# Cross-attention keys computed token-major with the same routine as the values, then transposed on the tensor engine; new step order for the Q/K/V phase

A Trainium2 kernel in Tile, reviewed for correctness before it was run.

## The reference

~~~python
import math
import jax, jax.numpy as jnp
from jax import lax
import numpy as np
D_MODEL = 1024
BATCH = 1
SEQ = 1024
DEPTH = 1
N_MEM = 256
EPS = 1e-6
S5_WIDTH = D_MODEL // 2
S5_GROUP = 16
S5_GROUPS = S5_WIDTH // S5_GROUP
S5_STATE = 64
DT_MIN = 1e-3
DT_MAX = 1e-1
M_WIDTH = D_MODEL // 2
M_HEADS = 4
M_HEAD_DIM = M_WIDTH // M_HEADS
M_CONV = 4
M_CHUNK = 128
X_HEADS = 4
X_HEAD_DIM = D_MODEL // X_HEADS
D_FF = ((8 * D_MODEL // 3 + 255) // 256) * 256
FFN_CONV = 3
IN_WIDTHS = (S5_WIDTH, M_WIDTH, M_WIDTH, M_WIDTH, M_WIDTH, M_HEADS, M_HEADS, 2 * D_MODEL)
IN_WIDTH = sum(IN_WIDTHS)
kernel_name = "hybrid_s5_mlstm_gated_xattn_convffn"
def _rmsnorm(x, g):
    xf = x.astype(jnp.float32)
    y = xf * lax.rsqrt(jnp.mean(xf * xf, axis=-1, keepdims=True) + EPS)
    return (y * g.astype(jnp.float32)).astype(x.dtype)
def _causal_dwconv(x, w, b):
    K, C = w.shape
    y = lax.conv_general_dilated(
        x, w[:, None, :].astype(x.dtype), window_strides=(1,), padding=[(K - 1, 0)],
        dimension_numbers=('NWC', 'WIO', 'NWC'), feature_group_count=C)
    return y + b.astype(x.dtype)
def _s5(u, lam_re, lam_im, b_re, b_im, c_re, c_im, d, log_dt, w_glu, b_glu):
    Bsz, L, _ = u.shape
    f32 = jnp.float32
    lam = lax.complex(lam_re.astype(f32), lam_im.astype(f32))
    dt = jnp.exp(log_dt.astype(f32))[:, None]
    a_bar = jnp.exp(lam * dt)
    b_mat = lax.complex(b_re.astype(f32), b_im.astype(f32))
    b_bar = ((a_bar - 1.0) / lam)[..., None] * b_mat
    ug = u.astype(f32).reshape(Bsz, L, S5_GROUPS, S5_GROUP)
    bu = jnp.einsum('blgh,gph->blgp', ug.astype(jnp.complex64), b_bar)
    a_seq = jnp.broadcast_to(a_bar, bu.shape)
    def combine(left, right):
        a_l, s_l = left
        a_r, s_r = right
        return a_r * a_l, a_r * s_l + s_r
    _, states = lax.associative_scan(combine, (a_seq, bu), axis=1)
    c_mat = lax.complex(c_re.astype(f32), c_im.astype(f32))
    y = jnp.einsum('blgp,ghp->blgh', states, c_mat).real + d.astype(f32) * ug
    y = jax.nn.gelu(y.reshape(Bsz, L, S5_WIDTH))
    y = y * jax.nn.sigmoid(y @ w_glu.astype(f32) + b_glu.astype(f32))
    return y.astype(u.dtype)
def _mlstm(q_in, k_in, v_in, o_in, i_pre, f_pre, conv_w, conv_b, b_i, b_f, norm_g):
    Bsz, L, _ = v_in.shape
    H, Dh, Lc = M_HEADS, M_HEAD_DIM, M_CHUNK
    NC = L // Lc
    f32 = jnp.float32
    qk = jax.nn.silu(_causal_dwconv(jnp.concatenate([q_in, k_in], axis=-1), conv_w, conv_b))
    q_raw, k_raw = jnp.split(qk, 2, axis=-1)
    def heads(t):
        return t.astype(f32).reshape(Bsz, NC, Lc, H, Dh).transpose(0, 3, 1, 2, 4)
    def gate(t, b):
        return (t.astype(f32) + b.astype(f32)).reshape(Bsz, NC, Lc, H).transpose(0, 3, 1, 2)
    q = heads(q_raw)
    k = heads(k_raw) * (Dh ** -0.5)
    v = heads(v_in)
    ig = gate(i_pre, b_i)
    logf = jax.nn.log_sigmoid(gate(f_pre, b_f))
    bcum = jnp.cumsum(logf, axis=-1)
    g_chunk = bcum[..., -1]
    a_end = g_chunk[..., None] - bcum + ig
    m_loc = jnp.max(a_end, axis=-1)
    def step(carry, xs):
        C, n, m = carry
        k_c, v_c, a_c, g_c, ml_c = xs
        m_new = jnp.maximum(g_c + m, ml_c)
        decay = jnp.exp(g_c + m - m_new)
        w = jnp.exp(a_c - m_new[..., None])
        C_new = decay[..., None, None] * C + jnp.einsum('bhs,bhsk,bhsv->bhkv', w, k_c, v_c)
        n_new = decay[..., None] * n + jnp.einsum('bhs,bhsk->bhk', w, k_c)
        return (C_new, n_new, m_new), (C, n, m)
    init = (jnp.zeros((Bsz, H, Dh, Dh), f32), jnp.zeros((Bsz, H, Dh), f32), jnp.zeros((Bsz, H), f32))
    xs = (k.transpose(2, 0, 1, 3, 4), v.transpose(2, 0, 1, 3, 4), a_end.transpose(2, 0, 1, 3),
          g_chunk.transpose(2, 0, 1), m_loc.transpose(2, 0, 1))
    _, (C_prev, n_prev, m_prev) = lax.scan(step, init, xs)
    C_prev = C_prev.transpose(1, 2, 0, 3, 4)
    n_prev = n_prev.transpose(1, 2, 0, 3)
    m_prev = m_prev.transpose(1, 2, 0)
    inter = bcum + m_prev[..., None]
    causal = jnp.tril(jnp.ones((Lc, Lc), dtype=bool))
    dlog = bcum[..., :, None] - bcum[..., None, :] + ig[..., None, :]
    dlog = jnp.where(causal, dlog, -jnp.inf)
    m_t = jnp.maximum(inter, jnp.max(dlog, axis=-1))
    s = jnp.einsum('bhctd,bhcsd->bhcts', q, k) * jnp.exp(dlog - m_t[..., None])
    inter_w = jnp.exp(inter - m_t)
    num = (inter_w[..., None] * jnp.einsum('bhctk,bhckv->bhctv', q, C_prev)
           + jnp.einsum('bhcts,bhcsv->bhctv', s, v))
    den = inter_w * jnp.einsum('bhctk,bhck->bhct', q, n_prev) + jnp.sum(s, axis=-1)
    h = num / jnp.maximum(jnp.abs(den), jnp.exp(-m_t))[..., None]
    h = h.transpose(0, 2, 3, 1, 4).reshape(Bsz, L, H, Dh)
    h = jax.nn.sigmoid(o_in.astype(f32)).reshape(Bsz, L, H, Dh) * h
    h = h * lax.rsqrt(jnp.mean(h * h, axis=-1, keepdims=True) + EPS)
    h = h * norm_g.astype(f32).reshape(H, Dh)
    return h.reshape(Bsz, L, M_WIDTH).astype(v_in.dtype)
def _cross_attn(h, mem_n, wq, wkv, wo):
    Bsz, L, _ = h.shape
    M = mem_n.shape[1]
    q = (h @ wq).reshape(Bsz, L, X_HEADS, X_HEAD_DIM)
    k, v = jnp.split(mem_n @ wkv, 2, axis=-1)
    k = k.reshape(Bsz, M, X_HEADS, X_HEAD_DIM)
    v = v.reshape(Bsz, M, X_HEADS, X_HEAD_DIM)
    s = jnp.einsum('blhd,bmhd->bhlm', q, k).astype(jnp.float32) * (X_HEAD_DIM ** -0.5)
    p = jax.nn.softmax(s, axis=-1).astype(h.dtype)
    o = jnp.einsum('bhlm,bmhd->blhd', p, v).reshape(Bsz, L, D_MODEL)
    return o @ wo
def _conv_ffn(h, w_up, conv_w, conv_b, w_down):
    u = _causal_dwconv(h @ w_up, conv_w, conv_b)
    a, b = jnp.split(u, 2, axis=-1)
    return (jax.nn.gelu(a) * b) @ w_down
def setup_inputs(seed: int = 0) -> dict:
    key = jax.random.key(seed)
    ks = iter(jax.random.split(key, 40))
    f32 = jnp.float32
    def nrm(shape, scale):
        return jax.random.normal(next(ks), shape, f32) * scale
    def gain(shape):
        return 1.0 + nrm(shape, 0.02)
    L_, G, P, Hs = DEPTH, S5_GROUPS, S5_STATE, S5_GROUP
    lam_im_base = jnp.pi * jnp.arange(P, dtype=f32)
    f_bias_base = jnp.linspace(3.0, 6.0, M_HEADS, dtype=f32)
    return {
        "x": nrm((BATCH, SEQ, D_MODEL), 1.0),
        "mem": nrm((BATCH, N_MEM, D_MODEL), 1.0),
        "mix_norm_g": gain((L_, D_MODEL)),
        "w_in": nrm((L_, D_MODEL, IN_WIDTH), D_MODEL ** -0.5),
        "s5_lam_re": -0.5 + nrm((L_, G, P), 0.01),
        "s5_lam_im": lam_im_base + nrm((L_, G, P), 0.01),
        "s5_b_re": nrm((L_, G, P, Hs), (2 * Hs) ** -0.5),
        "s5_b_im": nrm((L_, G, P, Hs), (2 * Hs) ** -0.5),
        "s5_c_re": nrm((L_, G, Hs, P), (2 * P) ** -0.5),
        "s5_c_im": nrm((L_, G, Hs, P), (2 * P) ** -0.5),
        "s5_d": nrm((L_, G, Hs), 1.0),
        "s5_log_dt": jax.random.uniform(next(ks), (L_, G), f32, math.log(DT_MIN), math.log(DT_MAX)),
        "s5_w_glu": nrm((L_, S5_WIDTH, S5_WIDTH), S5_WIDTH ** -0.5),
        "s5_b_glu": nrm((L_, S5_WIDTH), 0.01),
        "m_conv_w": nrm((L_, M_CONV, 2 * M_WIDTH), M_CONV ** -0.5),
        "m_conv_b": nrm((L_, 2 * M_WIDTH), 0.01),
        "m_b_i": nrm((L_, M_HEADS), 0.1),
        "m_b_f": f_bias_base + nrm((L_, M_HEADS), 0.1),
        "m_norm_g": gain((L_, M_WIDTH)),
        "w_br_s5": nrm((L_, S5_WIDTH, D_MODEL), S5_WIDTH ** -0.5),
        "w_br_m": nrm((L_, M_WIDTH, D_MODEL), M_WIDTH ** -0.5),
        "b_gate": nrm((L_, 2 * D_MODEL), 0.01),
        "w_out": nrm((L_, D_MODEL, D_MODEL), D_MODEL ** -0.5),
        "x_norm_g": gain((L_, D_MODEL)),
        "mem_norm_g": gain((L_, D_MODEL)),
        "x_wq": nrm((L_, D_MODEL, D_MODEL), D_MODEL ** -0.5),
        "x_wkv": nrm((L_, D_MODEL, 2 * D_MODEL), D_MODEL ** -0.5),
        "x_wo": nrm((L_, D_MODEL, D_MODEL), D_MODEL ** -0.5),
        "f_norm_g": gain((L_, D_MODEL)),
        "f_w_up": nrm((L_, D_MODEL, 2 * D_FF), D_MODEL ** -0.5),
        "f_conv_w": nrm((L_, FFN_CONV, 2 * D_FF), FFN_CONV ** -0.5),
        "f_conv_b": nrm((L_, 2 * D_FF), 0.01),
        "f_w_down": nrm((L_, D_FF, D_MODEL), D_FF ** -0.5),
        "final_norm_g": gain((D_MODEL,)),
    }
def reference(x, mem, mix_norm_g, w_in, s5_lam_re, s5_lam_im, s5_b_re, s5_b_im, s5_c_re, s5_c_im,
              s5_d, s5_log_dt, s5_w_glu, s5_b_glu, m_conv_w, m_conv_b, m_b_i, m_b_f, m_norm_g,
              w_br_s5, w_br_m, b_gate, w_out, x_norm_g, mem_norm_g, x_wq, x_wkv, x_wo,
              f_norm_g, f_w_up, f_conv_w, f_conv_b, f_w_down, final_norm_g):
    split_points = [sum(IN_WIDTHS[:i + 1]) for i in range(len(IN_WIDTHS) - 1)]
    for l in range(DEPTH):
        h = _rmsnorm(x, mix_norm_g[l])
        proj = h @ w_in[l]
        u_s5, q_in, k_in, v_in, o_in, i_pre, f_pre, gate_pre = jnp.split(proj, split_points, axis=-1)
        y_s5 = _s5(u_s5, s5_lam_re[l], s5_lam_im[l], s5_b_re[l], s5_b_im[l], s5_c_re[l], s5_c_im[l],
                   s5_d[l], s5_log_dt[l], s5_w_glu[l], s5_b_glu[l])
        y_m = _mlstm(q_in, k_in, v_in, o_in, i_pre, f_pre, m_conv_w[l], m_conv_b[l],
                     m_b_i[l], m_b_f[l], m_norm_g[l])
        gates = jax.nn.sigmoid((gate_pre + b_gate[l]).astype(jnp.float32)).astype(x.dtype)
        g_s5, g_m = jnp.split(gates, 2, axis=-1)
        merged = g_s5 * (y_s5 @ w_br_s5[l]) + g_m * (y_m @ w_br_m[l])
        x = x + merged @ w_out[l]
        h = _rmsnorm(x, x_norm_g[l])
        x = x + _cross_attn(h, _rmsnorm(mem, mem_norm_g[l]), x_wq[l], x_wkv[l], x_wo[l])
        h = _rmsnorm(x, f_norm_g[l])
        x = x + _conv_ffn(h, f_w_up[l], f_conv_w[l], f_conv_b[l], f_w_down[l])
    return _rmsnorm(x, final_norm_g)
_drawn_inputs = setup_inputs
def setup_inputs(seed=0):
    import zlib
    import numpy as np
    out = dict(_drawn_inputs(seed))
    spreads = {}
    factors = {'mix_norm_g': 2.811,
     's5_lam_re': 64.0,
     's5_lam_im': 40.056,
     's5_b_re': 57.272,
     's5_b_im': 57.056,
     's5_c_re': 56.304,
     's5_c_im': 57.576,
     's5_log_dt': 41.408,
     's5_b_glu': 8.0,
     'm_conv_b': 8.0,
     'm_b_i': 64.0,
     'm_norm_g': 5.616,
     'b_gate': 8.0,
     'x_norm_g': 8.0,
     'mem_norm_g': 8.0,
     'f_norm_g': 3.845,
     'f_conv_b': 8.0,
     'final_norm_g': 8.072}
    for name, (base, spread) in spreads.items():
        noise = np.random.default_rng([zlib.crc32(name.encode()), seed]).standard_normal(out[name].shape)
        drawn = base * np.exp(spread * noise) if base else spread * noise
        out[name] = __import__('jax').numpy.asarray(drawn.astype(out[name].dtype))
    for name, factor in factors.items():
        out[name] = (out[name] * factor).astype(out[name].dtype)
    return out
~~~

## The kernel before

This version passed the check below.

Parts that the change does not touch are left out, as marked.

~~~python
from contextlib import ExitStack
import functools
import math
import concourse.bass as bass
import concourse.tile as tile
from concourse import mybir
from concourse._compat import with_exitstack
from concourse.masks import make_identity
F32 = mybir.dt.float32
F32R = mybir.dt.float32r
I32 = mybir.dt.int32
AF = mybir.ActivationFunctionType
ALU = mybir.AluOpType
AX = mybir.AxisListType
PSUM = bass.MemoryType.PSUM
DRAM = bass.MemoryType.DRAM
P = 128
T = 1024
D = 1024
KD = D // P
NCH = T // P
EPS = 1e-6
MAGIC = 12582912.0
LOG2E = 1.4426950408889634
LN2_HI = 0.693359375
LN2_LO = -2.12194440e-4
INV2PI = 0.15915494309189535
DFF = 2816
NF = DFF // P
NH = 4
GROUPS = 32
CHG = 16
STATES = 64
BLK = 8
NBLK = T // BLK
PAIRS = GROUPS // 2
QP = 4
NS = 24
NV = 4
NR = 4
NZ = 6
NY = 18
NWARM = 8
ORDER = (
    "p0 r0 v0 p1 v1 g0 p2 r1 j0 m0 j1 m1 j2 m2 p3 s0 j3 m3 s1 s3 s2 y0 a0 a1 r2 a2 a3 r3 a4 y1 "
    "y2 y3 a5 a6 a7 "
).split()
QKV = (
    "k0 v0 q2 k1 v1 q3 k2 v2 k3 q4 v3 k4 v4 q5 k5 v5 v6 k6 v7 q6 k7 a0 a1 q7 "
).split()
COLS = {}
_at = 0
for _name, _n in (
    ("mix_g", 8), ("x_g", 8), ("f_g", 8), ("fin_g", 8), ("mem_g", 8), ("b_gate", 16),
    ("s5_d", 16), ("b_glu", 4), ("m_g", 4), ("mcw", 32), ("mcb", 8), ("fcw", 132), ("fcb", 44),
    ("lam_re", 16), ("lam_im", 16), ("log_dt", 16), ("b_i", 1), ("b_f", 1),
):
    COLS[_name] = (_at, _n)
    _at += _n
NCOLS = _at
def _f32r(v):
    import numpy as np
    b = np.float32(v).view(np.uint32).astype(np.int64)
    b = (b + 0x800) & ~0xFFF
    return float(np.uint32(b).view(np.float32))
TC1 = _f32r(INV2PI)
TC2 = _f32r(INV2PI - TC1)
TC3 = INV2PI - TC1 - TC2
@with_exitstack
def hybrid_layer(ctx: ExitStack, tc: tile.TileContext, a):
    nc = tc.nc
    cp = ctx.enter_context(tc.tile_pool(name="cp", bufs=1))
    sp = ctx.enter_context(tc.tile_pool(name="sp", bufs=1))
    wp = ctx.enter_context(tc.tile_pool(name="wp", bufs=2))
    sm = ctx.enter_context(tc.tile_pool(name="sm", bufs=1))
    pm = ctx.enter_context(tc.tile_pool(name="pm", bufs=1, space=PSUM))
    dr = ctx.enter_context(tc.tile_pool(name="dr", bufs=1, space=DRAM))
    seq = [0]
    def nm(s):
        seq[0] += 1
        return f"{s}_{seq[0]}"
    def S(dt=F32, shape=(P, T)):
        return sp.tile(list(shape), dt, tag="S", bufs=NS, name=nm("S"))
    def R(dt=F32):
        return sp.tile([P, T], dt, tag="R", bufs=NR, name=nm("R"))
    def Z(dt=F32):
        return sp.tile([P, T], dt, tag="Z", bufs=NZ, name=nm("Z"))
    def Y(dt=F32):
        return Yw(dt)[:, :512]
    def Yw(dt=F32):
        return sp.tile([P, 520], dt, tag="Y", bufs=NY, name=nm("Y"))
    def VV(dt=F32):
        return sp.tile([P, 1032], dt, tag="VV", bufs=NV, name=nm("VV"))
    def psM():
        return pm.tile([P, T], F32, tag="M", bufs=2, name=nm("M"))
    def psA():
        return pm.tile([P, 512], F32, tag="A", bufs=4, name=nm("A"))
    def small(shape, tag, bufs=1, dt=F32):
        return sm.tile(list(shape), dt, tag=tag, bufs=bufs, name=nm(tag))
    V, A, G, PE = nc.vector, nc.scalar, nc.gpsimd, nc.tensor
    cols = cp.tile([P, NCOLS], F32, name="cols")
# ... lines 102 to 106 left out
    ident = cp.tile([P, P], F32, name="ident")
    make_identity(nc, ident)
    ones = cp.tile([P, 1], F32, name="ones")
    G.memset(ones, 1.0)
    mask = cp.tile([P, P], F32, name="mask")
# ... lines 112 to 114 left out
    ctab = cp.tile([P, NBLK], F32, name="ctab")
    G.iota(ctab, pattern=[[1, NBLK]], base=0, channel_multiplier=0,
           allow_small_or_imprecise_dtypes=True)
    delta = cp.tile([P, CHG], F32, name="delta")
    V.tensor_tensor(out=delta[0:32], in0=ident[0:32, 0:CHG], in1=ident[0:32, CHG : 2 * CHG], op=ALU.add)
    halfpi = cp.tile([P, 1], F32, name="halfpi")
    V.memset(halfpi, math.pi / 2)
    mhalf = cp.tile([P, 8], F32, name="mhalf")
    V.memset(mhalf, -0.5)
    warm = cp.tile([P, P], F32, name="warm")
    V.memset(warm, 0.0)
    pw_ = psA()
    for _ in range(NWARM):
        PE.matmul(pw_[:, :P], warm, warm, start=True, stop=True)
    class Halves:
        def __init__(self, tiles):
            self.tiles = tiles
        def __getitem__(self, key):
            w = key[1]
            i = w.start // 512
            return self.tiles[i][:, w.start - 512 * i : w.stop - 512 * i]
    def split(hi, lo, src, lo_eng=None):
        A.copy(out=hi, in_=src)
        (lo_eng or V).tensor_tensor(out=lo, in0=src, in1=hi.bitcast(F32), op=ALU.subtract)
    wcount = [0]
    low = [V, V]
    def load_w(src, shape, alloc=None):
        fw = shape[0] * shape[1]
        raw = wp.tile([P, T], F32, tag="WR", name=nm("WR"))[:, :fw]
        nc.sync.dma_start(out=raw.rearrange("p (k n) -> p k n", k=shape[0]), in_=src)
        if alloc is None:
            hi = wp.tile([P, T], F32R, tag="WH", name=nm("WH"))[:, :fw]
            lo = wp.tile([P, T], F32R, tag="WL", name=nm("WL"))[:, :fw]
        else:
            hi, lo = alloc(F32R)[:, :fw], alloc(F32R)[:, :fw]
        wcount[0] += 1
        split(hi, lo, raw, low[wcount[0] % 2])
        return (hi.rearrange("p (k n) -> p k n", k=shape[0]),
                lo.rearrange("p (k n) -> p k n", k=shape[0]))
    def gemm_part(ps, wk, xh, xl, width, first, last):
        wh, wl = wk
        spans = [(s, min(s + 512, width)) for s in range(0, width, 512)]
        for lhsT, rhs, is_first, is_last in ((wh, xh, True, False), (wh, xl, False, False), (wl, xh, False, True)):
            for s, e in spans:
                PE.matmul(ps[:, s:e], lhsT, rhs[:, s:e], start=first and is_first, stop=last and is_last)
    def ntile(src, xs, nk=KD, width=T):
        wh, wl = load_w(src, (nk, P))
        ps = psM()
        for k in range(nk):
            gemm_part(ps, (wh[:, k, :], wl[:, k, :]), xs[k][0], xs[k][1], width, k == 0, k == nk - 1)
        return ps
    def rstd_col(sq, n, out, more=(), alloc=None):
# ... lines 167 to 175 left out
        else:
            ps = (alloc or psA)()
            for j in range(ntt):
                PE.matmul(ps[:, j : j + 1], sq[j // 4][:, (j % 4) * P : (j % 4) * P + P], ones[:, 0:1], start=True, stop=True)
            V.tensor_scalar(out=t[:, :ntt], in0=ps[:, :ntt], scalar1=1.0 / n, scalar2=EPS, op0=ALU.mult, op1=ALU.add)
        G.tensor_tensor(out=out, in0=t[:, :ntt], in1=mhalf[:, :ntt], op=ALU.pow)
    def bcast_col(cvec, halves):
        for i, ps in enumerate(halves):
            for j in range(4):
                PE.matmul(ps[:, j * P : (j + 1) * P], cvec[:, 4 * i + j : 4 * i + j + 1].broadcast_to([P, P]),
                          ident, start=True, stop=True)
    def rstd_bc(rcol, out):
        h = [psA(), psA()]
        bcast_col(rcol, h)
        for i in range(2):
            A.copy(out=out[:, 512 * i : 512 * i + 512], in_=h[i])
    def sq_acc(acc, x, first):
        if first:
# ... lines 194 to 198 left out
    def scaled_split(x, g, hi, lo):
        A.activation(out=hi, in_=x, func=AF.Copy, scale=g)
        V.scalar_tensor_tensor(out=lo, in0=x, scalar=g, in1=hi.bitcast(F32), op0=ALU.mult, op1=ALU.subtract)
        return hi, lo
    v_tiles = [VV() for _ in range(4)]
    vt4 = [v.rearrange("p (c h d) -> p c h d", c=2, h=NH) for v in v_tiles]
    for v in vt4:
# ... lines 206 to 211 left out
    for k in range(KD):
        wh, wl = load_w(a["w_u"][k].unsqueeze(1), (1, 384))
        xr = R()
        xh, xl = S(F32R), S(F32R)
        hx.append((xh, xl))
        halves = [slice(0, 512), slice(512, T)]
        parts = [halves] if k else [[halves[0]], [halves[1]]]
        for p_ in parts:
            w = slice(p_[0].start, p_[-1].stop)
            nc.sync.dma_start(out=xr[:, w], in_=a["xT"][k][:, w])
            scaled_split(xr[:, w], col("mix_g", k), xh[:, w], xl[:, w])
        for i in range(2):
            sq_acc(sqs[i], xr[:, halves[i]], k == 0)
        for p_ in parts:
            for w_, x_, f, l in ((wh, xh, True, False), (wh, xl, False, False), (wl, xh, False, True)):
                for j in range(3):
                    for h in p_:
                        PE.matmul(pus[j][h.start // 512], w_[:, 0, j * P : (j + 1) * P], x_[:, h],
                                  start=k == 0 and f, stop=k == KD - 1 and l)
    r1 = cp.tile([P, 8], F32, name="r1")
    rb = R()
    Ud = dr.tile([GROUPS, CHG, BLK * NBLK], F32, name="Ud")
    Yd = dr.tile([4, P, T], F32, name="Yd")
    Kd = dr.tile([GROUPS, CHG, 7 * CHG + P], F32, name="Kd")
# ... lines 236 to 284 left out
    BC = S()
# ... lines 286 to 372 left out
    def qv(t):
        return t.rearrange("p (q c) -> p q c", q=QP)
    def q4(t):
        return t.rearrange("p (q j h) -> p q j h", q=QP, j=BLK)
    def s5_params(qi):
# ... lines 378 to 426 left out
    def s5_run(qi, abt, es):
# ... lines 428 to 465 left out
        L = NBLK - 1
# ... lines 467 to 494 left out
    KG = ((0, 3), (3, 6), (6, 8))
    def v_half(half):
        wv = []
        for k0, k1 in KG:
            n_ = (k1 - k0) * 260
            raw = wp.tile([P, T], F32, tag="WR", name=nm("WR"))[:, :n_]
# ... lines 501 to 519 left out
    Rd = dr.tile([2, 32, P], F32, name="Rd")
    DSC = P ** -0.5
# ... lines 522 to 598 left out
    def mlstm_head(h, qt, kt, so):
# ... lines 600 to 614 left out
        for i in range(2):
            pt = psA()
            for c in range(4):
                PE.transpose(pt[:, c * P : (c + 1) * P], kt[:, (4 * i + c) * P : (4 * i + c + 1) * P], ident)
            V.tensor_tensor(out=qv(kw[i]), in0=qv(pt),
                            in1=gcol[:, 2, 8 * h + 4 * i : 8 * h + 4 * i + 4].unsqueeze(2).broadcast_to([P, 4, P]), op=ALU.mult)
        def ch(t, c):
            return t[c // 4][:, (c % 4) * P : (c % 4) * P + P]
        def cst(c):
            return Cs[c // 4][:, c % 4, :]
        for c0 in range(0, NCH - 1, 3):
            pc = psA()
            cr = range(c0, min(c0 + 3, NCH - 1))
            for c in cr:
                PE.matmul(pc[:, (c - c0) * 129 : (c - c0 + 1) * 129], ch(kw, c), vone(c, h), start=True, stop=True)
            for c in cr:
                pcc = pc[:, (c - c0) * 129 : (c - c0 + 1) * 129]
# ... lines 632 to 636 left out
        for i in range(2):
            pq = psA()
            for c in range(4 * i, 4 * i + 4):
                cs_ = slice(c * P, c * P + P)
                PE.matmul(pq[:, (c % 4) * P : (c % 4) * P + P], kt[:, cs_], qt[:, cs_], start=True, stop=True)
            V.scalar_tensor_tensor(out=dm[i], in0=pq, scalar=DSC, in1=dm[i], op0=ALU.mult, op1=ALU.mult)
        sot = [Y(), Y()]
        for i in range(2):
            pt = psA()
            for c in range(4):
                PE.transpose(pt[:, c * P : (c + 1) * P], so[:, (4 * i + c) * P : (4 * i + c + 1) * P], ident)
            A.copy(out=sot[i], in_=pt)
        dc = small([P, 4, NCH], "dc", 2)
        for c0 in range(0, NCH, 2):
            pq = psA()[:, :258].rearrange("p (c d) -> p c d", c=2)
            for c in (c0, c0 + 1):
                PE.matmul(pq[:, c - c0], ch(dm, c), vone(c, h), start=True, stop=c == 0)
                if c:
                    PE.matmul(pq[:, c - c0], ch(qw, c), cst(c), start=False, stop=True)
            gh = qv(sot[c0 // 4])[:, c0 % 4 : c0 % 4 + 2]
            V.tensor_copy(out=dc[:, 0, c0 : c0 + 2], in_=pq[:, :, P])
# ... lines 658 to 669 left out
        for i in range(2):
            V.tensor_tensor(out=qv(sot[i]), in0=qv(sot[i]), in1=dc[:, 3, 4 * i : 4 * i + 4].unsqueeze(2).broadcast_to([P, 4, P]), op=ALU.mult)
            pt = psA()
            for c in range(4):
                PE.transpose(pt[:, c * P : (c + 1) * P], ch(sot, 4 * i + c), ident)
            A.activation(out=ymt[i], in_=pt, func=AF.Copy, scale=col("m_g", h))
        return ymt
    def gate_tile(i, n):
        ps = ntile(a["w_in"][13 + 8 * i + n], hx)
        gt = R()
        V.tensor_tensor(out=gt, in0=ps, in1=rb, op=ALU.mult)
# ... lines 681 to 683 left out
    def merge_tile(i, n, ys, gt=None):
        gt = gt or gate_tile(i, n)
        pb = ntile(a["w_br"][i, n], ys, nk=4)
        if i == 1:
            merged.append([Y(), Y()])
            for j in range(2):
                hs = slice(512 * j, 512 * j + 512)
                V.tensor_tensor(out=merged[n][j], in0=gt[:, hs], in1=pb[:, hs], op=ALU.mult)
            return
        hi, lo = S(F32R) if n < 4 else Z(F32R), Halves([Y(F32R), Y(F32R)])
        for j in range(2):
            hs = slice(512 * j, 512 * j + 512)
            m_ = merged[n][j]
            V.tensor_tensor(out=gt[:, hs], in0=gt[:, hs], in1=pb[:, hs], op=ALU.mult)
            V.tensor_tensor(out=m_, in0=m_, in1=gt[:, hs], op=ALU.add)
            split(hi[:, hs], lo[:, hs], m_)
        mgs.append((hi, lo))
    prm, hp, ym, ymf, ysp = {}, {}, {}, {}, {}
    def ym_split(h):
        hi, lo = S(F32R), S(F32R)
        for i in range(2):
            hs = slice(512 * i, 512 * i + 512)
            split(hi[:, hs], lo[:, hs], ymf[h][i])
        ym[h] = (hi, lo)
    def y_load(j):
        y = Z()
        nc.sync.dma_start(out=y, in_=Yd[j])
        A.activation(out=y, in_=y, func=AF.Gelu_apprx_tanh)
        hi, lo = (VV(F32R)[:, :T], VV(F32R)[:, :T]) if j < 2 else (S(F32R), S(F32R))
        split(hi, lo, y)
        ysp[j] = (hi, lo, y)
    for step in ORDER:
        i = int(step[1])
        if step[0] == "p":
            prm[i] = s5_params(i)
        elif step[0] == "r":
            s5_run(i, *prm[i])
        elif step[0] == "v":
            v_half(i)
        elif step[0] == "g":
            gate_rows()
        elif step[0] == "j":
            hp[i] = proj_head(i)
        elif step[0] == "m":
            ymf[i] = mlstm_head(i, *hp[i])
        elif step[0] == "s":
            ym_split(i)
        elif step[0] == "y":
            y_load(i)
        else:
# ... lines 734 to 737 left out
    for j in range(4):
        ps = ntile(a["w_glu"][j], ysp, nk=4)
        hi, lo = (S(F32R), S(F32R)) if j < 2 else (VV(F32R)[:, :T], VV(F32R)[:, :T])
        for i in range(2):
            hs = slice(512 * i, 512 * i + 512)
            A.activation(out=ps[:, hs], in_=ps[:, hs], func=AF.Sigmoid, bias=col("b_glu", j))
            y_ = ysp[j][2][:, hs]
            V.tensor_tensor(out=y_, in0=y_, in1=ps[:, hs], op=ALU.mult)
            split(hi[:, hs], lo[:, hs], y_)
        y2.append((hi, lo))
    early.append(gate_tile(0, 1))
    for n in range(KD):
        merge_tile(0, n, y2, early[n] if n < 2 else None)
    X1d = dr.tile([KD, P, T], F32, name="X1d")
    def resid(ws, xs, x_of, g_name, alloc):
# ... lines 753 to 755 left out
        for n in range(KD):
            ps = ntile(ws[n], xs)
            xt = x_of(n)
            hi, lo = alloc(n)
            for j in range(2):
                hs = slice(512 * j, 512 * j + 512)
                xj = xt[:, hs]
                V.tensor_tensor(out=xj, in0=xj, in1=ps[:, hs], op=ALU.add)
                scaled_split(xj, col(g_name, n), hi[:, hs], lo[:, hs])
                if n == 0:
                    A.activation(out=sq[j], in_=xj, func=AF.Square)
                else:
                    t = Y()
                    A.activation(out=t, in_=xj, func=AF.Square)
                    V.tensor_tensor(out=sq[j], in0=sq[j], in1=t, op=ALU.add)
            A.dma_start(out=X1d[n], in_=xt)
            xg_.append((hi, lo))
        return xg_, sq
    def x_load(n):
        t = S()
        A.dma_start(out=t, in_=a["xT"][n])
        return t
    x1g, sq1 = resid(a["w_out"], mgs, x_load, "x_g",
                     lambda n: (VV(F32R)[:, :T], VV(F32R)[:, :T]) if n < 2 else (S(F32R), S(F32R)))
    NM = 256
    mhv = []
    mzt = Z()
    msq = [mzt[:, :512]]
    mt_ = mzt[:, 512:]
    for i in range(2):
        mr_ = Z()
        A.dma_start(out=mr_.rearrange("p (k m) -> p k m", k=4), in_=a["memT"][i])
        mh_, ml_ = S(F32R), S(F32R)
        for k4 in range(4):
            w = slice(k4 * NM, (k4 + 1) * NM)
            scaled_split(mr_[:, w], col("mem_g", 4 * i + k4), mh_[:, w], ml_[:, w])
            if i == 0 and k4 == 0:
                A.activation(out=msq[0][:, :NM], in_=mr_[:, w], func=AF.Square)
            else:
                A.activation(out=mt_[:, :NM], in_=mr_[:, w], func=AF.Square)
                V.tensor_tensor(out=msq[0][:, :NM], in0=msq[0][:, :NM], in1=mt_[:, :NM], op=ALU.add)
            mhv.append((mh_[:, w], ml_[:, w]))
    rm = cp.tile([P, 2], F32, name="rm")
    r2 = cp.tile([P, 8], F32, name="r2")
    rmb = cp.tile([P, NM], F32, name="rmb")
    Kt = [(R(F32R), Z(F32R)), (R(F32R), Z(F32R))]
    kv_k = [[t[:, (n % 4) * NM : (n % 4) * NM + NM] for t in Kt[n // 4]] for n in range(KD)]
    qx = []
    def q_tile(n):
        ps = ntile(a["w_q"][n], x1g)
        q0 = S(F32R)
        q_ = [(q0[:, :512], q0[:, 512:]), (Y(F32R), Y(F32R))]
        for j in range(2):
            split(*q_[j], ps[:, 512 * j : 512 * j + 512])
        qx.append(q_)
    def k_tile(n):
        ps = ntile(a["w_k"][n], mhv, width=NM)
        kf = Y()[:, :NM]
        V.tensor_tensor(out=kf, in0=ps[:, :NM], in1=rmb, op=ALU.mult)
        split(*kv_k[n], kf)
    def v_step(pv, k):
        wh, wl = load_w(a["w_vv"][k].unsqueeze(1), (1, D))
        for m in range(2):
            ms = slice(m * P, m * P + P)
            mh_, ml_ = mhv[k][0][:, ms], mhv[k][1][:, ms]
            for lhsT, rhs, f, l in ((mh_, wh, True, False), (mh_, wl, False, False), (ml_, wh, False, True)):
                for j in range(2):
                    PE.matmul(pv[2 * m + j], lhsT, rhs[:, 0, 512 * j : 512 * j + 512], start=k == 0 and f, stop=k == KD - 1 and l)
    low[:] = [V, V]
    q_tile(0)
    q_tile(1)
    rstd_col(msq, D, rm)
    rstd_col(sq1, D, r2)
    pmb = psA()
    for j in range(2):
        PE.matmul(pmb[:, j * P : (j + 1) * P], rm[:, j : j + 1].broadcast_to([P, P]), ident, start=True, stop=True)
    A.copy(out=rmb, in_=pmb[:, :NM])
    r2s = cp.tile([P, 8], F32, name="r2s")
    V.tensor_scalar_mul(r2s, r2, 256.0 ** -0.5)
    r2n = cp.tile([P, 8], F32, name="r2n")
    V.tensor_scalar_mul(r2n, r2, -(256.0 ** -0.5))
    pes = {}
    def att_probs(t0, h):
        ps = psA()
        for i in range(2):
            tok = slice((t0 + i) % 4 * P, ((t0 + i) % 4 + 1) * P)
            for d in range(2):
                (qh, ql), (kh, kl) = qx[2 * h + d][t0 // 4], kv_k[2 * h + d]
                for lhsT, rhs, f, l in ((qh, kh, d == 0, False), (qh, kl, False, False), (ql, kh, False, d == 1)):
                    PE.matmul(ps[:, i * NM : (i + 1) * NM], lhsT[:, tok], rhs, start=f, stop=l)
        mx = small([P, 4, 2], "mx", 3)
        V.reduce_max(out=mx[:, 0], in_=ps.rearrange("p (i m) -> p i m", i=2), axis=AX.X)
        V.tensor_tensor(out=mx[:, 1], in0=mx[:, 0], in1=r2n[:, t0 : t0 + 2], op=ALU.mult)
        pe = wp.tile([P, T], F32, tag="WR", name=nm("WR"))[:, :512] if h % 2 and (t0 or h > 2) else Y()
        for i in range(2):
            A.activation(out=pe[:, i * NM : (i + 1) * NM], in_=ps[:, i * NM : (i + 1) * NM], func=AF.Exp,
                         scale=r2s[:, t0 + i : t0 + i + 1], bias=mx[:, 1, i : i + 1], accum_out=mx[:, 2, i : i + 1])
        V.reciprocal(out=mx[:, 3], in_=mx[:, 2])
        pev = pe.rearrange("p (i m) -> p i m", i=2)
        V.tensor_tensor(out=pev, in0=pev, in1=mx[:, 3].unsqueeze(2).broadcast_to([P, 2, NM]), op=ALU.mult)
        return pe
    pv = [psA() for _ in range(4)]
    for step in QKV:
        n = int(step[1])
        if step[0] == "k":
            k_tile(n)
        elif step[0] == "q":
            q_tile(n)
        elif step[0] == "a":
            pes[n] = att_probs(0, n)
        else:
            v_step(pv, n)
        if step == "v7":
            Vt = [(R(F32R), R(F32R)), (Z(F32R), Z(F32R))]
            for m in range(2):
                for j in range(2):
                    js = slice(512 * j, 512 * j + 512)
                    scaled_split(pv[2 * m + j], rm[:, m : m + 1], Vt[m][0][:, js], Vt[m][1][:, js])
    oT = [(S(F32R), S(F32R)) for n in range(KD)]
    def att_turn(pe):
        pt = psA()
        for m in range(2):
            for i in range(2):
                PE.transpose(pt[:, (2 * m + i) * P : (2 * m + i + 1) * P], pe[:, i * NM + m * P : i * NM + (m + 1) * P], ident)
        pT = VV(F32R)
        ph, pl = pT[:, :512], pT[:, 512:1024]
        split(ph, pl, pt)
        return ph, pl
    def att_values(t0, h, ph, pl):
        w = slice(t0 * P, (t0 + 2) * P)
        po = psA()
        for d in range(2):
            o = po[:, d * NM : (d + 1) * NM]
            ns = slice((2 * h + d) * P, (2 * h + d + 1) * P)
            for m in range(2):
                ms = slice(m * NM, (m + 1) * NM)
                for lhsT, rhs, f, l in ((Vt[m][0], ph, m == 0, False), (Vt[m][0], pl, False, False), (Vt[m][1], ph, False, m == 1)):
                    PE.matmul(o, lhsT[:, ns], rhs[:, ms], start=f, stop=l)
            split(oT[2 * h + d][0][:, w], oT[2 * h + d][1][:, w], o)
    X2d = dr.tile([KD, P, T], F32, name="X2d")
    Gd = dr.tile([NF, P, T], F32, name="Gd")
    Cd = dr.tile([4, P, T], F32, name="Cd")
    H = H0, H1 = slice(0, 512), slice(512, T)
    r3 = cp.tile([P, 8], F32, name="r3")
    x2sq = Z()
    low[:] = [V, V]
    ow, x1 = [], []
    def x1_load(n):
        if n < KD:
            t = S()
            nc.sync.dma_start(out=t, in_=X1d[n])
            x1.append(t)
    def o_load(n):
        ow.append(load_w(a["w_o"][n % KD], (KD, P)))
    def o_tile(half, n):
        hs = H[half]
        wh, wl = ow.pop(0)
        ps = psA() if half else psM()[:, H0]
        for k in range(KD):
            gemm_part(ps, (wh[:, k, :], wl[:, k, :]), oT[k][0][:, hs], oT[k][1][:, hs], 512, k == 0, k == KD - 1)
        xj = x1[n][:, hs]
        V.tensor_tensor(out=xj, in0=xj, in1=ps, op=ALU.add)
# ... lines 918 to 934 left out
    X = {p: [None] * 4 for p in range(1, 8)}
    def put(p, i, f, alloc):
        t = alloc(F32R)
        X[p][i] = hi, lo = t[:, H0], t[:, H1]
        split(hi, lo, f)
    NE, HOLD = 8, 4
    wslot = [6]
    class Pair:
        BANK = {1: 0, 2: 0, 6: 1, 7: 2, 4: 2, 5: 3, 3: 3}
        FRESH = (1, 5, 6, 7)
# ... lines 945 to 947 left out
        def load(self, both):
            r0 = wp.tile([P, T], F32, tag="WR", name=nm("WR"))
# ... lines 950 to 971 left out
        def weights(self, p):
# ... lines 973 to 975 left out
            else:
                w = wp.tile([P, T], F32R, tag="WH" if k in (0, 4) else "WL", name=nm("W2"))
                hi, lo = w[:, H0], w[:, H1]
            split(hi, lo, self.src[p])
            self.w[p] = (hi, lo)
        def bank(self, i):
# ... lines 982 to 988 left out
        def product(self, p):
            ps = self.bank(self.BANK[p])
            wh, wl = self.w.pop(p)
            for i in range(4):
                c = slice(i * P, (i + 1) * P)
                xh, xl = X[p][i]
                for lhsT, rhs, f, l in ((wh, xh, p in self.FRESH and i == 0, False), (wh, xl, False, False), (wl, xh, False, i == 3)):
                    PE.matmul(ps, lhsT[:, c], rhs, start=f, stop=l, skip_group_check=True)
            if p == 1:
                self.ra = Z()
            elif p == 7:
                self.rb = S() if self.f < NE else Z()
            ra, rb = self.ra, self.rb
            if p == 1:
                A.copy(out=ra[:, H1], in_=ps)
            elif p == 2:
                A.copy(out=ra[:, H0], in_=ps)
                if HOLD <= self.f < NE:
                    A.dma_start(out=Cd[self.f - HOLD], in_=ra)
            elif p == 7:
                V.tensor_tensor(out=rb[:, H0], in0=ra[:, H1], in1=ps, op=ALU.add)
            else:
# ... lines 1011 to 1013 left out
        def conv(self, raw, ct):
            acc = S()
            A.activation(out=acc, in_=raw, func=AF.Identity, scale=col("fcw", 3 * ct + 2), bias=col("fcb", ct))
            for d_ in range(1, 3):
                V.scalar_tensor_tensor(out=acc[:, d_:], in0=raw[:, : T - d_], scalar=col("fcw", 3 * ct + 2 - d_),
# ... lines 1019 to 1026 left out
    FCH = 2
    def hidden(fs, alloc):
        gs = []
        for f in fs:
            g = alloc()
            nc.sync.dma_start(out=g, in_=Gd[f])
            hi, lo = S(F32R), S(F32R)
            split(hi, lo, g)
            gs.append((hi, lo))
        return gs
    def load_down(fs, alloc):
        return [load_w(a["w_down"][f].unsqueeze(1), (1, T), alloc) for f in fs]
    chunks = [list(range(f, f + FCH)) for f in range(0, NF - 2 * FCH, FCH)]
    pairs = [Pair(f) for f in range(NF)]
# ... lines 1041 to 1066 left out
    for n in range(KD):
# ... lines 1068 to 1072 left out
        if 1 <= n < 7:
            for m in ((), (0,), (1, 2), (3, 4), (5,), (6,), (7,))[n]:
                put(1 + m % 2, m // 2, normed(m, 0, pb), R if m % 2 else VV)
        if n == KD - 2:
            for k in range(3):
# ... lines 1078 to 1118 left out
    for k in range(2 * NE, len(jobs)):
        if jobs[k] == (NF - 1, 1):
            nxt = hidden(chunks[0], S), load_down(chunks[0], None)
            x2 = [VV()[:, :T] if n < 4 else R() for n in range(KD)]
            for n in range(KD):
                nc.sync.dma_start(out=x2[n], in_=X2d[n])
        up_job(k)
        weights(k + 7)
    def downs(ws, gs):
        for n in range(KD):
            if n % 2:
                ps = [psA(), psA()]
            else:
                m = psM()
                ps = [m[:, H0], m[:, H1]]
            cs_ = slice(n * P, (n + 1) * P)
            for i, ((wh, wl), (gh, gl)) in enumerate(zip(ws, gs)):
                for lhsT, rhs, f, l in ((wh, gh, i == 0, False), (wh, gl, False, False), (wl, gh, False, i == len(ws) - 1)):
                    for h, w in ((0, H0), (1, H1)):
                        PE.matmul(ps[h], lhsT[:, 0, cs_], rhs[:, w], start=f, stop=l)
# ... lines 1139 to 1152 left out
    r4 = cp.tile([P, 8], F32, name="r4")
    def down_part(ps, n, w, fs, first, last):
        cs_ = slice(n * P, (n + 1) * P)
        for i in fs:
            gemm_part(ps, (ws[i][0][:, 0, cs_], ws[i][1][:, 0, cs_]), gs[i][0][:, w], gs[i][1][:, w], w.stop - w.start,
                      first and i == fs[0], last and i == fs[-1])
    def span_sum(si, t0, t1, between):
        w, nt = slice(t0, t1), t1 - t0
        sq, more = Z(), []
        pss = {}
        if si == 0:
# ... lines 1164 to 1169 left out
            for n in range(KD):
                down_part(pss[n], n, w, (0, 1), True, False)
        for n in range(KD):
            if n == 4 and between is not None:
                between()
            if si == 0:
                ps = pss[n]
                down_part(ps, n, w, (2, 3), False, True)
            else:
                ps = (psA() if n % 3 else psM())[:, :nt]
                down_part(ps, n, w, (0, 1, 2, 3), True, True)
            xh_ = x2[n][:, w]
            V.tensor_tensor(out=xh_, in0=xh_, in1=ps[:, :nt], op=ALU.add)
# ... lines 1183 to 1191 left out
        return sq, more
    def span_norm(on_pool, t0, t1, sq, more):
        w, nt = slice(t0, t1), t1 - t0
        rc = r4[:, t0 // P : t1 // P]
        rstd_col([sq], D, rc, more)
        pb = psA()
        for j in range(nt // P):
            PE.matmul(pb[:, j * P : (j + 1) * P], rc[:, j : j + 1].broadcast_to([P, P]), ident, start=True, stop=True)
        rs = Y()[:, :nt]
        A.copy(out=rs, in_=pb[:, :nt])
        for n in range(0, KD, 2):
            o = S()[:, : 2 * nt].rearrange("p (n t) -> p n t", n=2)
            for i in range(2):
                xh_, g_ = x2[n + i][:, w], col("fin_g", n + i)
                if n + i in on_pool:
                    A.activation(out=o[:, i], in_=xh_, func=AF.Copy, scale=g_)
                    G.tensor_tensor(out=o[:, i], in0=o[:, i], in1=rs, op=ALU.mult)
                else:
                    V.scalar_tensor_tensor(out=o[:, i], in0=xh_, scalar=g_, in1=pb[:, :nt], op0=ALU.mult, op1=ALU.mult)
            (nc.sync, A)[n // 2 % 2].dma_start(out=a["out"][n : n + 2, :, w].rearrange("n p t -> p n t"), in_=o)
    ONP = ((1, 2, 4, 5, 7), (1, 4, 6), (1, 4, 7))
    norm = None
    for si, sp_ in enumerate(((0, 512), (512, 768), (768, 1024))):
        sums = span_sum(si, *sp_, norm)
        norm = functools.partial(span_norm, ONP[si], *sp_, *sums)
    norm()
def _layout(inp):
    import numpy as np
    def c(v):
        return np.ascontiguousarray(v)
    def chan(v):
        return np.asarray(v).reshape(-1, P).T
    w_in = np.asarray(inp["w_in"])[0]
    def ntiles(w):
        k, n = w.shape
        return c(w.reshape(k // P, P, n // P, P).transpose(2, 1, 0, 3))
    o = {}
    o["xT"] = c(np.asarray(inp["x"])[0].T.reshape(KD, P, T))
    o["memT"] = c(np.asarray(inp["mem"])[0].T.reshape(2, 4, P, 256).transpose(0, 2, 1, 3))
    sel = np.concatenate([w_in[:, 384:1536], w_in[:, 2048:2560], w_in[:, 2568:4616]], axis=1)
    o["w_in"] = ntiles(sel)
    o["w_u"] = c(w_in[:, :384].reshape(KD, P, 384))
    vif = np.concatenate([w_in[:, 1536:1792], w_in[:, 2560:2564], w_in[:, 1792:2048], w_in[:, 2564:2568]], axis=1)
    o["w_v"] = c(vif.reshape(KD, P, 2, 260).transpose(2, 0, 1, 3))
    o["w_glu"] = ntiles(np.asarray(inp["s5_w_glu"])[0])
    o["w_br"] = c(np.stack([ntiles(np.asarray(inp["w_br_s5"])[0]), ntiles(np.asarray(inp["w_br_m"])[0])]))
    o["w_out"] = ntiles(np.asarray(inp["w_out"])[0])
    o["w_q"] = ntiles(np.asarray(inp["x_wq"])[0])
    wkv = np.asarray(inp["x_wkv"])[0]
    o["w_k"] = ntiles(wkv[:, :D])
    o["w_vv"] = c(wkv[:, D:].reshape(KD, P, D))
    o["w_o"] = ntiles(np.asarray(inp["x_wo"])[0])
    up = np.asarray(inp["f_w_up"])[0].reshape(4, 2, P, 2, NF, P).transpose(4, 2, 3, 1, 0, 5)
    o["w_up"] = c(up.reshape(NF, P, 2 * T))
    o["w_down"] = c(np.asarray(inp["f_w_down"])[0].reshape(NF, P, D))
    def pairs(v):
        v = np.asarray(v)[0]
        return v.reshape(PAIRS, 2, STATES, *v.shape[2:]).transpose(1, 2, 0, *range(3, v.ndim + 1)).reshape(P, -1)
    o["s5_bc"] = c(np.concatenate([
        pairs(inp["s5_b_re"]), pairs(inp["s5_b_im"]),
        pairs(np.asarray(inp["s5_c_re"]).transpose(0, 1, 3, 2)), pairs(np.asarray(inp["s5_c_im"]).transpose(0, 1, 3, 2))], axis=1))
    parts = {
        "mix_g": chan(inp["mix_norm_g"]), "x_g": chan(inp["x_norm_g"]), "f_g": chan(inp["f_norm_g"]),
        "fin_g": chan(inp["final_norm_g"]), "mem_g": chan(inp["mem_norm_g"]), "b_gate": chan(inp["b_gate"]),
        "s5_d": np.concatenate([np.asarray(inp["s5_d"])[0].reshape(PAIRS, 32).T, np.zeros((96, PAIRS), np.float32)]), "b_glu": chan(inp["s5_b_glu"]), "m_g": chan(inp["m_norm_g"]),
        "mcw": np.asarray(inp["m_conv_w"])[0].reshape(4, 8, P).transpose(2, 1, 0).reshape(P, 32),
        "mcb": chan(inp["m_conv_b"]),
        "fcw": np.asarray(inp["f_conv_w"])[0].reshape(3, 44, P).transpose(2, 1, 0).reshape(P, 132),
        "fcb": chan(inp["f_conv_b"]),
        "lam_re": pairs(inp["s5_lam_re"]), "lam_im": pairs(inp["s5_lam_im"]),
        "log_dt": np.repeat(np.asarray(inp["s5_log_dt"])[0].reshape(PAIRS, 2).T, STATES, axis=0),
    }
    for n in ("b_i", "b_f"):
        parts[n] = np.zeros((P, 1), np.float32)
        parts[n][:32, 0] = np.repeat(np.asarray(inp["m_" + n])[0], 8)
    o["cols"] = c(np.concatenate([parts[n] for n in COLS], axis=1))
    return o
def build(shapes):
    import concourse.bacc as bacc
    nc = bacc.Bacc("TRN2", target_bir_lowering=False, num_devices=1, dynamic_dma_scratch_size=2048)
    a = {}
    for n, s in shapes.items():
        a[n] = nc.dram_tensor(f"in_{n}_dram", s, F32, kind="ExternalInput").ap()
    a["out"] = nc.dram_tensor("out_0_dram", (KD, P, T), F32, kind="ExternalOutput").ap()
    with tile.TileContext(nc, schedule_with_timeline_sim=True) as tc:
        hybrid_layer(tc, a)
    return nc
def kernel(**inputs):
    import numpy as np
    from concourse.bass_utils import run_bass_kernel_spmd
    o = _layout(inputs)
    nc = build({n: v.shape for n, v in o.items()})
    r = run_bass_kernel_spmd(nc, [{f"in_{n}_dram": v for n, v in o.items()}], core_ids=[0])
    out = r.results[0]["out_0_dram"]
    return np.ascontiguousarray(out.reshape(D, T).T).reshape(1, T, D)
~~~

## The change

The change builds the memory keys the way the values are already built. Each memory slice is the stationary operand and a full 1024-column weight row streams past it, so K uses 512-wide matmuls instead of 256-wide ones. The K result sits in four PSUM banks, is scaled per memory token by `rm` while it is copied out, and is then turned with PE transposes into the `kv_k` layout that attention reads. This drops the broadcast of `rm` into `rmb`, and the `QKV` order is rewritten so that query tiles fill the gaps.

~~~diff
--- before.py
+++ after.py
@@ -45,9 +45,9 @@
     "p0 r0 v0 p1 v1 g0 p2 r1 j0 m0 j1 m1 j2 m2 p3 s0 j3 m3 s1 s3 s2 y0 a0 a1 r2 a2 a3 r3 a4 y1 "
     "y2 y3 a5 a6 a7 "
 ).split()
 QKV = (
-    "k0 v0 q2 k1 v1 q3 k2 v2 k3 q4 v3 k4 v4 q5 k5 v5 v6 k6 v7 q6 k7 a0 a1 q7 "
+    "k0 k1 q2 k2 k3 q3 k4 k5 k6 k7 e0 q4 t0 v0 v1 v2 q5 v3 v4 v5 v6 v7 q6 a0 a1 q7 "
 ).split()
 COLS = {}
 _at = 0
 for _name, _n in (
@@ -796,9 +796,8 @@
                 V.tensor_tensor(out=msq[0][:, :NM], in0=msq[0][:, :NM], in1=mt_[:, :NM], op=ALU.add)
             mhv.append((mh_[:, w], ml_[:, w]))
     rm = cp.tile([P, 2], F32, name="rm")
     r2 = cp.tile([P, 8], F32, name="r2")
-    rmb = cp.tile([P, NM], F32, name="rmb")
     Kt = [(R(F32R), Z(F32R)), (R(F32R), Z(F32R))]
     kv_k = [[t[:, (n % 4) * NM : (n % 4) * NM + NM] for t in Kt[n // 4]] for n in range(KD)]
     qx = []
     def q_tile(n):
@@ -807,15 +806,19 @@
         q_ = [(q0[:, :512], q0[:, 512:]), (Y(F32R), Y(F32R))]
         for j in range(2):
             split(*q_[j], ps[:, 512 * j : 512 * j + 512])
         qx.append(q_)
-    def k_tile(n):
-        ps = ntile(a["w_k"][n], mhv, width=NM)
-        kf = Y()[:, :NM]
-        V.tensor_tensor(out=kf, in0=ps[:, :NM], in1=rmb, op=ALU.mult)
-        split(*kv_k[n], kf)
-    def v_step(pv, k):
-        wh, wl = load_w(a["w_vv"][k].unsqueeze(1), (1, D))
+    def k_turn(km):
+        for b in range(4):
+            pt = psA()
+            for i in range(4):
+                n, m = 2 * b + i // 2, i % 2
+                PE.transpose(pt[:, i * P : (i + 1) * P], km[m][:, n * P : (n + 1) * P], ident)
+            hi, lo = Kt[b // 2]
+            ks = slice(b % 2 * 512, b % 2 * 512 + 512)
+            split(hi[:, ks], lo[:, ks], pt)
+    def kv_step(pv, w, k):
+        wh, wl = load_w(w[k].unsqueeze(1), (1, D))
         for m in range(2):
             ms = slice(m * P, m * P + P)
             mh_, ml_ = mhv[k][0][:, ms], mhv[k][1][:, ms]
             for lhsT, rhs, f, l in ((mh_, wh, True, False), (mh_, wl, False, False), (ml_, wh, False, True)):
@@ -825,12 +828,8 @@
     q_tile(0)
     q_tile(1)
     rstd_col(msq, D, rm)
     rstd_col(sq1, D, r2)
-    pmb = psA()
-    for j in range(2):
-        PE.matmul(pmb[:, j * P : (j + 1) * P], rm[:, j : j + 1].broadcast_to([P, P]), ident, start=True, stop=True)
-    A.copy(out=rmb, in_=pmb[:, :NM])
     r2s = cp.tile([P, 8], F32, name="r2s")
     V.tensor_scalar_mul(r2s, r2, 256.0 ** -0.5)
     r2n = cp.tile([P, 8], F32, name="r2n")
     V.tensor_scalar_mul(r2n, r2, -(256.0 ** -0.5))
@@ -853,19 +852,27 @@
         V.reciprocal(out=mx[:, 3], in_=mx[:, 2])
         pev = pe.rearrange("p (i m) -> p i m", i=2)
         V.tensor_tensor(out=pev, in0=pev, in1=mx[:, 3].unsqueeze(2).broadcast_to([P, 2, NM]), op=ALU.mult)
         return pe
-    pv = [psA() for _ in range(4)]
+    pk = [psA() for _ in range(4)]
     for step in QKV:
         n = int(step[1])
         if step[0] == "k":
-            k_tile(n)
+            kv_step(pk, a["w_kk"], n)
+        elif step[0] == "e":
+            km = [VV()[:, :T] for _ in range(2)]
+            for m in range(2):
+                for j in range(2):
+                    A.activation(out=km[m][:, 512 * j : 512 * j + 512], in_=pk[2 * m + j], func=AF.Copy, scale=rm[:, m : m + 1])
+        elif step[0] == "t":
+            k_turn(km)
+            pv = [psA() for _ in range(4)]
         elif step[0] == "q":
             q_tile(n)
         elif step[0] == "a":
             pes[n] = att_probs(0, n)
         else:
-            v_step(pv, n)
+            kv_step(pv, a["w_vv"], n)
         if step == "v7":
             Vt = [(R(F32R), R(F32R)), (Z(F32R), Z(F32R))]
             for m in range(2):
                 for j in range(2):
@@ -1237,9 +1244,9 @@
     o["w_br"] = c(np.stack([ntiles(np.asarray(inp["w_br_s5"])[0]), ntiles(np.asarray(inp["w_br_m"])[0])]))
     o["w_out"] = ntiles(np.asarray(inp["w_out"])[0])
     o["w_q"] = ntiles(np.asarray(inp["x_wq"])[0])
     wkv = np.asarray(inp["x_wkv"])[0]
-    o["w_k"] = ntiles(wkv[:, :D])
+    o["w_kk"] = c(wkv[:, :D].reshape(KD, P, D))
     o["w_vv"] = c(wkv[:, D:].reshape(KD, P, D))
     o["w_o"] = ntiles(np.asarray(inp["x_wo"])[0])
     up = np.asarray(inp["f_w_up"])[0].reshape(4, 2, P, 2, NF, P).transpose(4, 2, 3, 1, 0, 5)
     o["w_up"] = c(up.reshape(NF, P, 2 * T))
~~~

## The check

The check is the build for the chip, then a run in the instruction-level simulator with its race detector on. The run must end, and the outputs must be finite and agree with the reference within bounds. The ways it can end:

A. it passes
B. a data race: two accesses to the same memory (SBUF, PSUM or DRAM) that nothing orders, a PSUM bank conflict among them
C. a semaphore race: a wait that different increments can meet, or an increment or clear that is not ordered with a wait and can change what the wait sees
D. deadlock or hang: instructions wait on each other for ever, whether the build finds the cycle, the simulator stops, or the run times out
E. NaN or inf turns up in an output or on the way
F. wrong values: finite, but they differ from the reference by more than the check allows
G. a read of memory that was never written or still holds another tile's data, or an access out of bounds
H. the build refuses the kernel: no space, an operand or instruction that the hardware rules do not allow, or a check of the builder such as low-precision accumulation
I. the chip stops the program with an error

## The review, before the run

**Layout and arithmetic of the new K path.** `kv_step(pk, a["w_kk"], n)` is the old value step with the weight passed in. `w_kk` is `(KD, P, D)`, the same as `w_vv`, and `shapes` picks it up from `_layout`. `pk[2 * m + j]` holds memory tokens of half `m` and channels of half `j`, and `e0` scales it by `rm[:, m : m + 1]`, as the value path does. In `k_turn`, block `i` of turn `b` is channel tile `2b + i//2`, memory half `i % 2`. It lands at column `b%2*512 + (i//2)*256 + (i%2)*128` of `Kt[b//2]`, which is exactly `kv_k[n]`. This is safe.

**PSUM values.** Each `pk` and `pv` tile is one bank with one open group. `start` is set only for `k == 0 and f`, and `stop` comes at the end. Query tiles use tag M. The transposes are fp32 and nothing accumulates on them. This is safe.

**PSUM slots.** Tag A has 4 slots, and `pk` takes all four at `k0`. No other step up to `e0` asks for tag A. The four `pt` tiles need `pk` released, and `pv` follows `pt`. So everything on tag A after `k7` waits for the copies at `e0`.

**SBUF slots at `e0`.** This is the place that deserves the least trust. `km = [VV()[:, :T] for _ in range(2)]` needs two slots of tag VV, and `NV = 4`.

At this point VV holds `x1g`. The allocator passed to `resid` is `(VV(F32R)[:, :T], VV(F32R)[:, :T]) if n < 2 else (S(F32R), S(F32R))`. The hi and lo parts of `x1g[0]` and `x1g[1]` therefore occupy four of four slots.

Every `q_tile` runs `ntile(a["w_q"][n], x1g)`, which reads all eight k entries. These four tiles are released only after the last reader, `q7`. In the old code the next VV user was `att_turn`, after the whole loop, so the question never arose.

**Can the scheduler hoist q4 to q7 past the blocked `e0`?** The weight ring decides this. From `k7` on, the load order is k7, q4, v0, v1, v2, q5, v3 to v7, q6, q7. WR, WH and WL have 2 slots each, and tiles of one tag are first written in code order.

- `q4` can run, because its weights come before `v0` and its PSUM is tag M.
- `v0` and `v1` weights then fill both WH and both WL slots.
- `v0`'s matmuls write `pv[0]`, a tag A tile. All four A slots still belong to `pk`, whose release waits for the copies into `km`.
- `v2` weights wait for `v0`'s matmuls, and `q5` weights queue behind `v2`.

The cycle is `km` → release of `x1g[0..1]` → `q7` → weight slots held by `v0`/`v1` → `pv` → release of `pk` → the copies into `km`. No legal reordering breaks it. Putting `km` in a tag with free slots, or finishing all query tiles before `e0`, would.

**Other items.**
- `Kt` still takes its R and Z tiles, now first written in `k_turn`.
- `pe` for `a0` and `a1` is still a Y tile, because `h % 2 and (t0 or h > 2)` is false for both.
- Removing `kf` and `rmb` only frees space, and no reader of `rmb` remains in the shown code.
- `rm` is written by `rstd_col` before any use, and Tile orders the Pool write against the ScalarE read.
- The numerics keep the three-product split, with the scaling applied before the split as before.

Chances: A 4%, B 1%, C 1%, D 90%, E 0%, F 1%, G 1%, H 2%, I 0%.

Forecast: D

## The result

The version deadlocked.

~~~text
DeadlockException: Deadlock detected!
Tile VV_852_6007 (needed by I-6009, InstActivation from kernel.py::865) is waiting for a slot of tag 'VV' of pool 'sp' (bufs=4); all of that tag's slots are held by VV_716_5028, VV_717_5029, VV_723_5096, VV_724_5097.
Tile WH_876_6145 (needed by I-6147, InstTensorCopy from kernel.py::137) is waiting for a slot of tag 'WH' of pool 'wp' (bufs=2); all of that tag's slots are held by WH_870_6109, WH_873_6127.
Tile WR_885_6223 (needed by I-6224, InstDMACopy from kernel.py::144) is waiting for a slot of tag 'WR' of pool 'wp' (bufs=2); all of that tag's slots are held by WR_875_6143, WR_878_6161.
If the tiles on a line above must be live at the same time, raise bufs= for their tag or give some of them another tag.
  line 1290, in kernel: nc = build({n: v.shape for n, v in o.items()})
  line 1283, in build: with tile.TileContext(nc, schedule_with_timeline_sim=True) as tc:
~~~

## The repair

A later version passed the same check. Against the failing version:

~~~diff
--- before.py
+++ after.py
@@ -853,19 +853,19 @@
         pev = pe.rearrange("p (i m) -> p i m", i=2)
         V.tensor_tensor(out=pev, in0=pev, in1=mx[:, 3].unsqueeze(2).broadcast_to([P, 2, NM]), op=ALU.mult)
         return pe
     pk = [psA() for _ in range(4)]
     for step in QKV:
         n = int(step[1])
         if step[0] == "k":
             kv_step(pk, a["w_kk"], n)
         elif step[0] == "e":
-            km = [VV()[:, :T] for _ in range(2)]
+            km = [S() for _ in range(2)]
             for m in range(2):
                 for j in range(2):
                     A.activation(out=km[m][:, 512 * j : 512 * j + 512], in_=pk[2 * m + j], func=AF.Copy, scale=rm[:, m : m + 1])
         elif step[0] == "t":
             k_turn(km)
             pv = [psA() for _ in range(4)]
         elif step[0] == "q":
             q_tile(n)
         elif step[0] == "a":
~~~

## Why

The fault is `km = [VV()[:, :T] for _ in range(2)]` in step `e0`. Tag VV has four slots (`NV = 4`), and four live tiles already fill it.

**The holders.** `resid` is called with `(VV(F32R)[:, :T], VV(F32R)[:, :T]) if n < 2`, so `x1g[0]` and `x1g[1]` take four VV tiles. The name counter confirms this. After hi and lo of n = 0 (716, 717), the trip n = 1 names WR, WH, WL, M and S (718 to 722), then its own pair (723, 724). Those four are the holders the tool lists. Every `q_tile` reads them through `ntile(a["w_q"][n], x1g)`, so they stay live until `q7`.

**Code order.** The holders are written in `resid`, before `e0`. The waiter, VV_852, is first written in `e0`. The last reads that would free the holders, `q5` to `q7`, come after `e0`. An earlier write therefore waits for later reads, and that wait can end only if those reads can be moved up.

**Why they cannot be moved up.** Counting names on from 852 and 853 (`km`) gives:

| Step | Names |
|---|---|
| `q4` | 854–860 |
| `pt` | 861–864 |
| `pv` | 865–868 |
| `v0` | WR 869, WH 870, WL 871 |
| `v1` | WR 872, WH 873, WL 874 |
| `v2` | WR 875, WH 876, WL 877 |
| `q5` | 878–884 |
| `v3` | starts at WR_885 |

The other two lines of the message now read directly. WH_876 (`v2`) waits behind WH_870 (`v0`) and WH_873 (`v1`). WR_885 (`v3`) waits behind WR_875 (`v2`) and WR_878 (`q5`). The raw weights of `q5` have a slot, but its WH tile stands behind that of `v2`.

`v0` and `v1` keep their weights because their matmuls write `pv`. The `pv` banks follow `pt` on tag A, and all four A slots are `pk` until the `e0` activations have copied them out. Those activations are the instructions waiting for VV. The cycle closes:

- the copies into `km` wait for the release of `x1g[0]` and `x1g[1]`;
- that release waits for `q5` to `q7`;
- `q5` waits for the weight slots of `v0` and `v1`;
- `v0` and `v1` wait for `pv`;
- `pv` waits for `pk`;
- `pk` waits for the copies into `km`.

**The repair.** It has one line, `km = [S() for _ in range(2)]`. Tag S has 24 slots. By the visible code, `x1g` holds 12 (n = 2 to 7), the memory slices hold 4 and `q0` to `q3` hold 4. With `km` the count at `e0` is 22. It reaches 24 at `q5` if `km` is still live. At `q7`, with `km` released, it is at most 24, and less once the steps up to `v7` have released the memory slices. The copies can then run, `pk` is freed, and the chain moves. This cures the fault: the wait that closed the cycle is gone, and no check is turned off.

The `w_kk` layout, the scale by `rm`, `k_turn`, the removal of `rmb` and the new `QKV` string all stay as they were in the passing version. The new order and the tag A reuse are links in the cycle, but they do not deadlock once `km` has slots.

**Not settled.** The lines left out may hold further S tiles, so the S count rests on visible code plus the pass. Raising `NV` to 6, or running all query tiles before `e0`, would attack the same link; both are not run, and space for the first is unknown.

## On a chip

The builder stops while scheduling, as the traceback through `tile.TileContext` shows, so no program exists to load on a chip. If the same waits were emitted by hand as semaphores, the engines would stand still: the Trainium skill's "Debugging Trainium Hangs" names unsatisfiable dependencies or semaphore waits as a cause of hangs. That second case is not run.

## The review in hindsight

The forecast and the cause were both right. The deciding step was asking who already lives in tag VV at `e0` and until when: "The hi and lo parts of `x1g[0]` and `x1g[1]` therefore occupy four of four slots", followed by "released only after the last reader, `q7`".

That alone would not have proved a deadlock, because Tile may move ready work ahead. The review therefore went on to ask whether `q4` to `q7` could be hoisted, and closed that way out with the two-slot weight ring and the order of first writes. The tool's WH and WR lines show this part of the chain tile for tile: `v0` and `v1` hold WH, while `v2` and `q5` hold WR. `q4`'s weight tiles are absent from the holders, which fits the statement that it can run.

Its first suggested cure, a tag with free slots, is the one the repair took. The review did not name such a tag or count its slots; counting S would have given 22 of 24 at `e0`. No real error is visible.

## What to carry to other kernels

When a change adds a tile to a shared tag in the middle of a phase, list the tiles of that tag that are live there and find the last reader of each. If that reader stands later in the code, check whether it can be moved up: weight rings filled in code order and PSUM tiles that hold every slot of their tag can block it. Follow the chain of waits through every tag until it ends or closes on itself, and count a candidate tag's live tiles before moving the buffer there.
